# A change to a kernel

A Trainium2 kernel in Tile. Each change is traced through the code before it is run; then its result is given, and at the end why.

## The inputs

From the reference program:

~~~python
D_MODEL = 1024
BATCH = 1
SEQ = 256
DEPTH = 2
BLOCK = 128
EPS = 1e-6
ML_HEADS = 4
ML_HEAD_DIM = 128
ML_WIDTH = ML_HEADS * ML_HEAD_DIM
ML_CONV = 4
SG_GROUPS = 4
SG_GROUP_DIM = 128
SG_WIDTH = SG_GROUPS * SG_GROUP_DIM
FOX_HEADS = 4
FOX_HEAD_DIM = 128
FOX_WIDTH = FOX_HEADS * FOX_HEAD_DIM
DIFF_HEADS = 4
DIFF_QK_DIM = 64
DIFF_V_DIM = 128
DIFF_WIDTH = DIFF_HEADS * DIFF_V_DIM
ROPE_THETA = 500000.0
ROPE_DIMS = DIFF_QK_DIM // 4
D_FF = 2816
N_EXPERTS = 8
TOP_K = 2
D_FF_EXPERT = 3584
EVEN_SPLITS = (ML_WIDTH, ML_WIDTH, ML_WIDTH, ML_WIDTH, 2 * ML_HEADS, SG_WIDTH, SG_WIDTH)
ODD_SPLITS = (FOX_WIDTH, FOX_WIDTH, FOX_WIDTH, FOX_HEADS,
              DIFF_HEADS * 2 * DIFF_QK_DIM, DIFF_HEADS * 2 * DIFF_QK_DIM, DIFF_WIDTH)
EVEN_PROJ = sum(EVEN_SPLITS)
ODD_PROJ = sum(ODD_SPLITS)
kernel_name = "hybrid_mlstm_gmlp_fox_diff_moe"
~~~

The reference program's inputs, by name, type and shape:

~~~text
x: float32 [1, 256, 1024]
even_norm_mix: float32 [1, 1024]
even_w_in: float32 [1, 1024, 3080]
even_ml_conv_w: float32 [1, 4, 1024]
even_ml_conv_b: float32 [1, 1024]
even_ml_gate_b: float32 [1, 2, 4]
even_ml_norm_g: float32 [1, 512]
even_sg_norm_g: float32 [1, 512]
even_sg_w: float32 [1, 4, 128, 128]
even_sg_b: float32 [1, 4, 128]
even_w_out: float32 [1, 1024, 1024]
even_norm_ffn: float32 [1, 1024]
ffn_w_gate_up: float32 [1, 1024, 5632]
ffn_w_down: float32 [1, 2816, 1024]
odd_norm_mix: float32 [1, 1024]
odd_w_in: float32 [1, 1024, 3076]
odd_fox_f_b: float32 [1, 4]
odd_diff_lambda: float32 [1, 4, 64]
odd_diff_norm_g: float32 [1, 128]
odd_w_out: float32 [1, 1024, 1024]
odd_norm_ffn: float32 [1, 1024]
moe_w_router: float32 [1, 1024, 8]
moe_w_gate_up: float32 [1, 8, 1024, 7168]
moe_w_down: float32 [1, 8, 3584, 1024]
final_norm: float32 [1024]
~~~

## The kernel

This version passes the check below. Parts that the changes do not touch are left out, as marked.

~~~python
import math
from contextlib import ExitStack, contextmanager
import numpy as np
import concourse.bass as bass
import concourse.tile as tile
from concourse import mybir
from concourse._compat import with_exitstack
F32 = mybir.dt.float32
F32R = mybir.dt.float32r
BF16 = mybir.dt.bfloat16
I32 = mybir.dt.int32
AF = mybir.ActivationFunctionType
OP = mybir.AluOpType
AX = mybir.AxisListType
PSUM = bass.MemoryType.PSUM
D = 1024
S = 256
# ... lines 18 to 20 left out
NE = 8
DFE = 3584
NJ = DFE // 512
CAP = 128
WIDE = 3
NARROW = 64
PLACES = (0, 3, 1, 4, 2, 5, 6, 7)
ALONE = 3
# ... lines 29 to 35 left out
LOOKAHEAD = 2
LAMBDA_INIT = 0.8 - 0.6 * math.exp(-0.3 * 1)
C_NORM = 0
C_CONVW = 32
C_CONVB = 64
C_SGB = 72
C_MLG = 76
C_DNG = 80
C_GI = 81
C_GF = 82
C_FF = 83
C_COS = 84
C_SIN = 100
N_CONST = 116
@with_exitstack
# ... lines 51 to 57 stand in the diff
    raw_p = ctx.enter_context(tc.tile_pool(name="raw", bufs=1))
    pre_stack = ctx.enter_context(ExitStack())
    pre = pre_stack.enter_context(tc.tile_pool(name="pre", bufs=1, side="right"))
    ring = [(raw_p, f"raw{i}") for i in range(RAW_BUFS)]
    spare = [ring.pop() for _ in range(SPARE)]
    def more_slots(n):
        p = ctx.enter_context(tc.tile_pool(name=f"raw_{len(ring)}", bufs=1, reuse_waits="tile"))
        ring.extend((p, f"raw{len(ring)}") for _ in range(n))
    def take(shape, dt, keep=False):
        p, name = slot = ring.pop(0)
        if not keep:
# ... lines 69 to 79 stand in the diff
        hi = hl_p.tile([128, 1024], F32R, name="whi")
        p, name = spare[0]
        lo = p.tile([128, 1024], F32R, name=name)
        ring.append(spare.pop(0))
        spare.append(slot)
        n = 1024 // cuts
        for i in range(0, 1024, n):
            done = (ACT.activation(hi[:, i:i + n], r[:, i:i + n], AF.Copy),
                    DVE.tensor_sub(lo[:, i:i + n], r[:, i:i + n], hi[:, i:i + n].bitcast(F32)))
        return hi, lo, done
    def whole_block(src, k):
# ... lines 91 to 97 stand in the diff
    def split_block(src, k, after=None, loaded=None, cuts=1, log=None):
        tiles = []
        for h, raw in enumerate(loaded or [load(src[h]) for h in range(2)]):
            with behind(*(after[h] if after else ())):
                hi, lo, done = split(raw, cuts)
            n = 2048 // k
            for i in range(k // 2):
                tiles.append((hi[:, i * n:(i + 1) * n], lo[:, i * n:(i + 1) * n]))
        if log is not None:
            log.append(done)
        return tiles
    def mm3(o, a, b, first, last):
        PE.matmul(o, a[0], b[0], start=first, stop=False)
        PE.matmul(o, a[0], b[1], start=False, stop=False)
        return PE.matmul(o, a[1], b[0], start=False, stop=last)
    def mm64(o, half, a, b, first, last):
        return PE.matmul(o[64 * half:64 * half + 64], a, b, start=first, stop=last)
    def transpose(o, i, n=128):
        return PE.transpose(o, i, ident[:n, :n])
    def cols(pair, k, sl):
        return pair[0][:, k, sl], pair[1][:, k, sl]
    TS = (slice(0, 128), slice(128, 256))
    NS = (slice(0, 512), slice(512, 1024))
    cst = const.tile([128, N_CONST], F32, name="cst")
    ACT.dma_start(cst, cst_in)
    x_sb, x_slots = zip(*(take([128, D], F32, keep=True) for _ in range(2)))
    w0 = []
    for n in range(2):
        for t in range(2):
            SP.dma_start(x_sb[t][:, NS[n]], x_in[:, t, NS[n]])
        w0.append(load(ew_s[0][n]))
# ... lines 129 to 131 left out
    POOL.memset(ident, 0.0)
    POOL.affine_select(ident, ident, pattern=[[-1, 128]], base=0, channel_multiplier=1,
# ... lines 134 to 137 left out
    ACT.activation(mhalf, ones[:, :8], AF.Copy, scale=-0.5)
# ... lines 139 to 141 left out
    POOL.affine_select(sel, ones[:4, None, :128].to_broadcast([4, 4, 128]), pattern=[[-1, 4], [0, 128]], base=0,
                       channel_multiplier=1, compare_op=OP.is_equal, fill=0.0)
    def junk(n, pool=pre):
        return pool.tile([128, 512], BF16, name="junk")[:, :n]
    def rms_scale(pool, ss, n, name, w, gain=1.0):
        ms = pool.tile([128, w], F32, name=name + "_ms")
        DVE.tensor_scalar(ms, ss, 1.0 / n, EPS, op0=OP.mult, op1=OP.add)
        r = pool.tile([128, w], F32, name=name + "_r")
        POOL.tensor_tensor(r, ms, mhalf[:, :w], op=OP.pow)
        if gain != 1.0:
            r2 = pool.tile([128, w], F32, name=name + "_r2")
            DVE.tensor_scalar(r2, r, gain, None, op0=OP.mult)
            return r2
        return r
    def scale_split(p, g, dst, k0, t):
        f = pre.tile([128, 4, 128], F32, name="ssplit", bufs=2)
        scaled = DVE.tensor_mul(f, p, g[:, :, None].to_broadcast([128, 4, 128]))
        hi, lo = (d[:, k0:k0 + 4, TS[t]] for d in dst)
        return scaled, ACT.activation(hi, f, AF.Copy), DVE.tensor_sub(lo, f, hi.bitcast(F32))
    @contextmanager
    def behind(*instructions):
        with ExitStack() as st:
            for i in instructions:
                st.enter_context(tc.issue_after(i.ins))
            yield
    class Norm:
        def __init__(self, psum, idx):
            self.psum, self.idx, self.n = psum, idx, 0
            self.hT = (main.tile([128, 8, 256], F32R, name="hTh"), main.tile([128, 8, 256], F32R, name="hTl"))
            self.ss = pre.tile([128, 2, 2], F32, name="nss", bufs=2)
        def half(self, t, n, added=None, mm=None):
            self.added, self.n = added, self.n + 1
            if self.n < 4:
                self.turn(t, n)
        def turn(self, t, n):
            xs = x_sb[t][:, NS[n]]
            p = self.psum.tile([128, 4, 128], F32, name="wk")
            for k in range(4):
                transpose(p[:, k], xs[:, k * 128:(k + 1) * 128])
            c0 = C_NORM + 8 * self.idx + 4 * n
            self.last = scale_split(p, cst[:, c0:c0 + 4], self.hT, 4 * n, t)
            if (t, n) != (1, 0):
                self.square(t, n)
        def square(self, t, n):
            with behind(self.last[1]):
                ACT.activation(junk(512), x_sb[t][:, NS[n]], AF.Square, accum_out=self.ss[:, n, t:t + 1])
        def finish(self, *mm):
            with behind(*mm):
                self.turn(1, 1)
# ... lines 191 to 203 left out
    def split_T(psum, y, dst, k0, t, scale=None):
# ... lines 205 to 213 left out
    def proj_tok(hT, src0, src1, psum, t_outer=False):
        acc = [psum.tile([128, 512], F32, name="acc") for _ in range(2)]
        w = []
        for kg, src in enumerate((src0, src1)):
# ... lines 218 to 227 left out
    def proj_chan(hT, src, psum, tag="acc", mid=None, **kw):
# ... lines 229 to 245 left out
    def gate_proj(gw, hT, psum, mid=None):
# ... lines 247 to 255 left out
        ACT.activation(az, az, AF.Exp, scale=-1.0)
        ACT.activation(az, az, AF.Ln, bias=1.0)
        lf = pool.tile([n, 256], F32, name="lsf")
        DVE.tensor_scalar(lf, z, bias, 0.0, op0=OP.add, op1=OP.min)
        DVE.tensor_sub(lf, lf, az)
        return lf
    def x_add(acc, t, n):
        xs = x_sb[t][:, NS[n]]
        return DVE.tensor_add(xs, acc, xs)
    def out_proj(yT, src, psum, done):
# ... lines 266 to 273 left out
        for t in range(2):
            for n in range(2):
                for k in range(4, 8):
                    mm = mm3(acc[t][n], cols(yT, k, TS[t]), (w[k][0][:, NS[n]], w[k][1][:, NS[n]]), False, k == 7)
                with behind(*wait):
                    added = x_add(acc[t][n], t, n)
                wait = done(t, n, added, mm) or ()
    def even_mixer(psum, pool, nm):
# ... lines 282 to 332 left out
        ACT.activation(fl_r, fl_r, AF.Exp, scale=-1.0)
        va = [pool.tile([128, 4, 129], F32, name=f"va{t}") for t in range(2)]
        acc = proj_tok(hT, ew_t[0], ew_t[1], psum)
        for t in range(2):
            DVE.memset(va[t][:, :, 128:129], 1.0)
            ACT.activation(va[t][:, :, 0:128], acc[t].rearrange("p (h d) -> p h d", h=4), AF.Copy,
                           scale=nm.r[:, t:t + 1])
# ... lines 340 to 365 left out
        for hh in range(2):
# ... lines 367 to 371 left out
        for c in range(2):
# ... lines 373 to 379 left out
            for hh in range(2):
# ... lines 381 to 383 left out
                dst = nd[:, 2 * hh:2 * hh + 2]
# ... lines 385 to 409 left out
        POOL.affine_select(sgm, sgm, pattern=[[0, 4], [1, 128]], base=0, channel_multiplier=-1,
                           compare_op=OP.is_ge, fill=0.0)
# ... lines 412 to 449 left out
    def ffn(psum, pool, nm, done):
# ... lines 451 to 454 left out
        def up(p):
            a = (pool.tile([128, 2, 256], F32R, name="ah", bufs=3), pool.tile([128, 2, 256], F32R, name="al", bufs=3))
            gu = []
# ... lines 458 to 461 left out
            for i in range(2):
                g, u = gu.pop(0) if gu else proj_chan(hT, ff_gu[2 * p + i], psum, "wk")
                gs = pool.tile([128, 256], F32, name="gs", bufs=2)
# ... lines 465 to 467 left out
                at = pool.tile([128, 256], F32, name="at", bufs=2)
# ... lines 469 to 473 left out
        def down(p):
            w = split_block(ff_d[p], 2)
            a = acts.pop(p)
            for k in range(2):
                for t in range(2):
                    for n in range(2):
                        mm3(acc[t][n], cols(a, k, TS[t]), (w[k][0][:, NS[n]], w[k][1][:, NS[n]]),
                            p == 0 and k == 0, False)
# ... lines 482 to 499 left out
    def odd_mixer(psum, nm, release):
        hT = nm.hT
        stack = [ExitStack() for _ in range(3)]
        late, mid, pool = (st.enter_context(tc.tile_pool(name=n, bufs=1, side="right"))
# ... lines 504 to 509 left out
        after = [(nm.last[1], nm.added)]
# ... lines 511 to 667 left out
    class Router:
        def __init__(self, psum, pool, rt):
            self.psum, self.pool, self.rt, self.n = psum, pool, rt, 0
            self.slots = pool.tile([128, 2, 128], F32, name="slots")
            self.number_slots(0, 0)
            DVE.tensor_mul(wr, wr, cst[:, C_NORM + 24:C_NORM + 32, None].to_broadcast([128, 8, 8]))
            self.low = pool.tile([128, 8, 8], F32, name="low")
            POOL.affine_select(self.low, ones[:, None, :8].to_broadcast([128, 8, 8]), pattern=[[1, 8], [-1, 8]],
                               base=0, channel_multiplier=0, compare_op=OP.is_gt, fill=0.0)
            self.tri = rt.tile([128, 128], F32, name="tri")
            POOL.affine_select(self.tri, ones, pattern=[[1, 128]], base=0, channel_multiplier=-1,
                               compare_op=OP.is_gt, fill=0.0)
            self.hh = main.tile([128, 2, D], F32R, name="hTh")
            self.hl = main.tile([128, 2, D], F32R, name="hTl")
            self.gr = pool.tile([128, 2, 8, 2], F32, name="gr")
            self.selm = pool.tile([128, 2, 8], F32, name="selm")
            self.pos = pool.tile([128, 2, 8], F32, name="pos")
            self.ss = pool.tile([128, 2, 2], F32, name="rss")
            bank = psum.tile([128, 2, 128], F32, name="acc")
            self.spare, lp = bank[:, 1], bank[:, 0].rearrange("p (a b) -> p a b", b=8)
            self.lp, self.pp = [lp[:, t] for t in range(2)], lp[:, 2:4]
            self.lg = pool.tile([128, 2, 8], F32, name="rlg")
            self.iota = pool.tile([128, 8], F32, name="iota")
            POOL.iota(self.iota, pattern=[[1, 8]], base=0, channel_multiplier=0, allow_small_or_imprecise_dtypes=True)
            self.places = pool.tile([128, 8], F32, name="places")
            POOL.iota(self.places[:, 0:6], pattern=[[1, 3], [3, 2]], base=0, channel_multiplier=0,
                      allow_small_or_imprecise_dtypes=True)
            POOL.iota(self.places[:, 6:8], pattern=[[1, 2]], base=6, channel_multiplier=0,
                      allow_small_or_imprecise_dtypes=True)
        def half(self, t, n, added, mm):
# ... lines 698 to 708 left out
            else:
# ... lines 710 to 716 left out
                with behind(*self.copied):
                    self.logits(1, 0, a)
                    last = self.logits(1, 1, b)
# ... lines 720 to 726 left out
                with behind(last, filled):
                    last = self.busy(3)
                with behind(last):
                    last = self.position(1)
# ... lines 731 to 754 left out
        def split(self, t, n):
            xs = x_sb[t][:, NS[n]]
            with behind(self.copied[1]):
                ACT.activation(self.hh[:, t, NS[n]], xs, AF.Copy)
                self.squared = ACT.activation(junk(512, self.rt), xs, AF.Square, accum_out=self.ss[:, n, t:t + 1])
            self.split_done = DVE.tensor_sub(self.hl[:, t, NS[n]], xs, self.hh[:, t, NS[n]].bitcast(F32))
        def ranked(self, pool, out, v):
            other = v[:, None, :].to_broadcast([128, 8, 8])
            own = v[:, :, None].to_broadcast([128, 8, 8])
            gt = pool.tile([128, 8, 8], F32, name="gt", bufs=2)
            eq = pool.tile([128, 8, 8], F32, name="eq", bufs=2)
            DVE.tensor_tensor(eq, other, own, op=OP.is_equal)
            DVE.tensor_tensor(gt, other, own, op=OP.is_gt)
            DVE.tensor_mul(eq, eq, self.low)
            DVE.tensor_add(gt, gt, eq)
            DVE.reduce_sum(out, gt, axis=AX.X)
        def rank(self, t):
            rt, lg = self.rt, self.lg[:, t]
            DVE.tensor_copy(lg, self.lp[t])
            rank = rt.tile([128, 8], F32, name="rank", bufs=2)
            self.ranked(rt, rank, lg)
            return DVE.tensor_scalar(self.selm[:, t], rank, 1.5, None, op0=OP.is_lt)
        def position(self, t):
            pp = self.pp
            last = PE.matmul(pp[:, t], self.tri, self.selm[:, t], start=True, stop=t == 0)
            if t:
                last = PE.matmul(pp[:, t], ones[:, :128], self.selm[:, 0], start=False, stop=True)
            DVE.tensor_copy(self.pos[:, t], pp[:, t])
            return last
        def one_hot(self, i, t, oh=None):
            if oh is None:
                oh = self.pool.tile([128, 2, 128], F32R, name=f"oh{int(PLACES[i] >= WIDE)}", bufs=2)
            pos, selm = (self.pos, self.selm) if i == 0 else (self.pos_p, self.selm_p)
            self.marked = DVE.tensor_scalar(oh[:, t], self.slots[:, int(PLACES[i] >= WIDE)], pos[:, t, i:i + 1],
                                            selm[:, t, i:i + 1], op0=OP.is_equal, op1=OP.mult)
            return oh
        def gather(self, k, p, oh, t):
            for src in (self.hh, self.hl):
                i = PE.matmul(p, src[:, t, k * 128:(k + 1) * 128], oh[:, t, :p.shape[-1]],
                              start=t == 0 and src is self.hh, stop=t == 1 and src is self.hl)
            return i
        def gates(self):
            rt = self.pool
            s = rt.tile([128, 2], F32, name="rsum")
            DVE.tensor_add(s, self.ss[:, 0], self.ss[:, 1])
            r = rms_scale(rt, s, D, "r", 2)
            lg, lr = rt.tile([128, 2, 8], F32, name="rl2"), self.lg
            for t in range(2):
                DVE.tensor_scalar(lg[:, t], lr[:, t], r[:, t:t + 1], None, op0=OP.mult)
            mx = rt.tile([128, 2], F32, name="rmx")
            DVE.reduce_max(mx, lg, axis=AX.X)
            DVE.tensor_sub(lg, lg, mx[:, :, None].to_broadcast([128, 2, 8]))
            ACT.activation(lg, lg, AF.Exp)
            DVE.tensor_mul(lg, lg, self.selm)
            sm = rt.tile([128, 2], F32, name="rsm")
            DVE.reduce_sum(sm, lg, axis=AX.X)
            DVE.reciprocal(sm, sm)
            DVE.tensor_mul(lg, lg, sm[:, :, None].to_broadcast([128, 2, 8]))
            DVE.tensor_copy(self.gr[:, :, 0, 0], lg[:, :, 0])
            DVE.tensor_copy(self.gr[:, :, :, 1], r[:, :, None].to_broadcast([128, 2, 8]))
            self.gate = lg
        def order(self, psum):
            pool = self.pool
            p = psum.tile([128, 8], F32, name="tr")
            for t in range(2):
                PE.matmul(p, ones, self.selm[:, t], start=t == 0, stop=t == 1)
            n = pool.tile([128, 2, 8], F32, name="count")
            DVE.tensor_copy(n[:, 0], p)
            DVE.tensor_copy(n[:, 1], p)
            DVE.memset(n[:, 1, 0:1], 4.0 * S)
            rank = pool.tile([128, 8], F32, name="erank")
            self.ranked(pool, rank, n[:, 1])
            over = pool.tile([128, 8], F32, name="over")
            DVE.tensor_scalar(over, rank, WIDE - 0.5, float(CAP - NARROW), op0=OP.is_gt, op1=OP.mult)
            DVE.tensor_add(over, over, n[:, 0])
            most = pool.tile([128, 1], F32, name="most")
            DVE.reduce_max(most, over, axis=AX.X)
            self.full = pool.tile([128, 1], I32, name="full")
            DVE.tensor_copy(self.full, most)
            has = pool.tile([128, 8, 8], F32, name="has")
            DVE.tensor_tensor(has, rank[:, None, :].to_broadcast([128, 8, 8]),
                              self.places[:, :, None].to_broadcast([128, 8, 8]), op=OP.is_equal)
            pr = pool.tile([128, 8, 8], F32, name="gt", bufs=2)
            DVE.tensor_mul(pr, has, self.iota[:, None, :].to_broadcast([128, 8, 8]))
            idf = pool.tile([128, 8], F32, name="idf")
            DVE.reduce_sum(idf, pr, axis=AX.X)
            self.ids = pool.tile([128, 8], I32, name="ids")
            DVE.tensor_copy(self.ids, idf)
            self.pos_p = pool.tile([128, 2, 8], F32, name="pos_p")
            self.selm_p = pool.tile([128, 2, 8], F32, name="selm_p")
            for src, dst in ((self.pos, self.pos_p), (self.selm, self.selm_p), (self.gate, self.gr[:, :, :, 0])):
                for t in range(2):
                    pr = pool.tile([128, 8, 8], F32, name="gt", bufs=2)
                    DVE.tensor_mul(pr, has, src[:, t, None, :].to_broadcast([128, 8, 8]))
                    DVE.reduce_sum(dst[:, t], pr, axis=AX.X)
    def experts(psum, pool, rt, first=False):
        nonlocal x_sb
# ... lines 852 to 858 stand in the diff
            steps, rest = wide[:ALONE], wide[ALONE:]
            done = 0
            for n, step in enumerate(rest):
                upto = (n + 1) * (len(slim) - LAST) // len(rest)
# ... lines 863 to 868 stand in the diff
            if s < len(steps):
                i, j = steps[s]
                order = [(gu, kg) for gu in range(2) for kg in range(2)]
                if narrow[i]:
                    order = [(gu, kg) for kg in range(2) for gu in range(2)]
                blocks += [(i, moe_gu, (j, gu, kg), 4, narrow[i] or (first and s == 0)) for gu, kg in order]
# ... lines 875 to 901 stand in the diff
                OH[i] = rt.one_hot(i, t, rt.oh if t else None)
                rt.oh = OH[i]
        def gather(i, begun=()):
            n = NARROW if narrow[i] else 128
            if narrow[i]:
                turns = rows[1].index(i) % 2
                xt = [small[:, 512 * turns:512 * turns + 512].rearrange("p (k n) -> p k n", k=8)]
            else:
                both = main.tile([128, 8, 2, n], F32R, name="yTh")
                xt = [both[:, :, part] for part in range(2)]
                if begun:
                    xt.append(take([128, 8, n], F32))
            for k in range(8):
                if k < len(begun):
                    p = begun[k]
                else:
                    if k % 4 == 0 or k == len(begun):
                        bank = psum.tile([128, 4, n], F32, name="tr")
                    p = bank[:, k % 4]
                for t in range(1 if k < len(begun) else 0, 2):
                    rt.gather(k, p, OH[i], t)
# ... lines 923 to 932 stand in the diff
            p = psum.tile([128, 2], F32, name="tr")
            G[i] = pool.tile([128, 2], F32, name=f"gs{int(narrow[i])}", bufs=2)
            for t in range(2):
                PE.matmul(p, OH[i][:, t].bitcast(F32), rt.gr[:, t, i], start=t == 0, stop=t == 1)
            DVE.tensor_copy(G[i], p)
        def back(i):
            oh = OH.pop(i)
            p = psum.tile([128, 2, 128], F32, name="tr")
# ... lines 941 to 961 stand in the diff
                        kk = kg * 4 + k
                        if len(xt) > 2 and j == 0:
                            for c in range(2):
# ... lines 965 to 1039 stand in the diff
                y = take([128, 512], F32)
                ACT.activation(y, Y[i][0], AF.Copy, scale=g)
                return y
            y = [take([128, 2, 512], F32R) for _ in range(2)]
            for n in range(2):
                ACT.activation(y[n][:, 0], Y[i][n], AF.Copy, scale=g)
# ... lines 1046 to 1071 stand in the diff
        one_hot(0, 1 if first else 0)
        last = gather(0, rt.xp if first else ())
        if first:
# ... lines 1075 to 1112 stand in the diff
        xf = [tmp[:, NS[t]] for t in range(2)]
        o = [pool.tile([128, 512], F32, name=n) for n in ("ah", "al")]
        for t in range(2):
            ACT.activation(junk, x_sb[t][:, NS[0]], AF.Square, accum_out=ss[:, t, 0:1])
            DVE.tensor_scalar(ms[:, t:t + 1], ss[:, t, 0:1], 1.0 / D, EPS, op0=OP.mult, op1=OP.add)
            POOL.tensor_mul(xf[t], x_sb[t][:, NS[0]], fbc[:, NS[0]])
        ACT.activation(junk, x_sb[0][:, NS[1]], AF.Square, accum_out=ss[:, 0, 1:2])
        x1 = x_sb[1][:, NS[1]]
        last = DVE.scalar_tensor_tensor(o[1], x1, 1.0, x1, op0=OP.mult, op1=OP.mult, accum_out=ss[:, 1, 1:2])
        for t in range(2):
            POOL.tensor_scalar(ms[:, t:t + 1], ss[:, t, 1:2], 1.0 / D, ms[:, t:t + 1], op0=OP.mult, op1=OP.add)
            POOL.tensor_tensor(r[:, t:t + 1], ms[:, t:t + 1], mhalf[:, 0:1], op=OP.pow)
        for t in range(2):
            rows = out[t * 128:(t + 1) * 128]
            ACT.activation(xf[t], xf[t], AF.Copy, scale=r[:, t:t + 1])
            ACT.dma_start(rows[:, NS[0]], xf[t])
            with behind(last):
                DVE.scalar_tensor_tensor(o[t], x_sb[t][:, NS[1]], r[:, t:t + 1], fbc[:, NS[1]], op0=OP.mult, op1=OP.mult)
            SP.dma_start(rows[:, NS[1]], o[t])
    def release(stage):
        more_slots(SLOTS[stage])
    with tc.tile_pool(name="psA", bufs=4, space=PSUM) as psum:
        nm = Norm(psum, 0)
        nm.lasts = []
        for n in range(2):
            for t in range(2):
                nm.turn(t, n)
            nm.lasts.append(nm.last)
        nm.square(1, 0)
        with behind(*nm.last):
            nm.scales()
        with tc.tile_pool(name="even", bufs=1, side="right") as pool:
            yT = even_mixer(psum, pool, nm)
        nm = Norm(psum, 1)
        out_proj(yT, ew_o, psum, nm.half)
        with tc.tile_pool(name="ffn", bufs=1, side="right") as pool:
            nm2 = Norm(psum, 2)
            ffn(psum, pool, nm, nm2.half)
        yT = odd_mixer(psum, nm2, release)
        pre_stack.close()
        moe = ctx.enter_context(tc.tile_pool(name="moe", bufs=1, side="right"))
        with tc.tile_pool(name="rt", bufs=1, side="right") as rt_p:
            with behind(*nm2.last):
                rt = Router(psum, moe, rt_p)
            release(2)
            out_proj(yT, ow_o, psum, rt.half)
    ring.extend(x_slots)
# ... lines 1160 to 1166 stand in the diff
    experts(ps, ex, rt, True)
    final_norm(ps, ex, *fin)
    fullest = nc.values_load(rt.full[0:1, 0:1], min_val=0, max_val=S + CAP)
    with tc.If(fullest > CAP):
        experts(ps, ex, rt)
        final_norm(ps, ex, *fin)
def _k4(w):
    n = w.shape[1] // 512
    return w.reshape(2, 2, 2, 128, n, 512).transpose(4, 0, 1, 3, 2, 5).reshape(2 * n, 2, 128, 1024)
def _k8(w):
    n = w.shape[1] // 256
    return w.reshape(2, 4, 128, n, 256).transpose(3, 0, 2, 1, 4).reshape(n, 2, 128, 1024)
def _k2(w):
    return w.reshape(w.shape[0] // 256, 2, 128, 1024)
def _lay(i):
    f = np.float32
    a = {}
    a["x"] = i["x"].reshape(2, 128, D).transpose(1, 0, 2)
    cst = np.zeros((128, N_CONST), f)
    for n, name in enumerate(("even_norm_mix", "even_norm_ffn", "odd_norm_mix", "odd_norm_ffn")):
        cst[:, C_NORM + 8 * n:C_NORM + 8 * n + 8] = i[name].reshape(8, 128).T
    cst[:, C_CONVW:C_CONVW + 32] = i["even_ml_conv_w"].reshape(4, 8, 128).transpose(2, 1, 0).reshape(128, 32)
    cst[:, C_CONVB:C_CONVB + 8] = i["even_ml_conv_b"].reshape(8, 128).T
    cst[:, C_SGB:C_SGB + 4] = i["even_sg_b"].reshape(4, 128).T
    cst[:, C_MLG:C_MLG + 4] = i["even_ml_norm_g"].reshape(4, 128).T
    cst[:, C_DNG] = i["odd_diff_norm_g"].reshape(128)
    cst[0:4, C_GI] = i["even_ml_gate_b"][0, 0]
    cst[0:4, C_GF] = i["even_ml_gate_b"][0, 1]
    cst[0:4, C_FF] = i["odd_fox_f_b"][0]
    inv = f(500000.0) ** (-np.arange(8, dtype=f) / f(8))
    ang = np.arange(S, dtype=f)[:, None] * inv[None, :]
    cst[:, C_COS:C_COS + 16] = np.cos(ang).reshape(2, 128, 8).transpose(1, 0, 2).reshape(128, 16)
    cst[:, C_SIN:C_SIN + 16] = np.sin(ang).reshape(2, 128, 8).transpose(1, 0, 2).reshape(128, 16)
    a["cst"] = cst
# ... lines 1201 to 1208 left out
    a["fin"] = i["final_norm"].reshape(1, D)
# ... lines 1210 to 1212 left out
    a["ff_gu"] = _k8(i["ffn_w_gate_up"][0].reshape(D, 2, 22, 128).transpose(0, 2, 1, 3).reshape(D, 2 * DFF))
# ... lines 1214 to 1217 left out
    a["moe_gu"] = i["moe_w_gate_up"][0].reshape(NE, 2, 2, 2, 128, 2, NJ, 512).transpose(
        0, 6, 5, 1, 2, 4, 3, 7).reshape(NE, NJ, 2, 2, 2, 128, 1024)
    a["moe_d"] = i["moe_w_down"][0].reshape(NE, 14, 2, 128, 1024)
    return a
def kernel(**inputs):
# ... lines 1223 to 1227 left out
    arrays, args = {}, []
    for name, a in _lay({k: np.asarray(v) for k, v in inputs.items()}).items():
        a = np.ascontiguousarray(a)
        arrays[f"in_{name}_dram"] = a
        args.append(nc.dram_tensor(f"in_{name}_dram", a.shape, _mybir.dt.from_np(a.dtype), kind="ExternalInput").ap())
    args.append(nc.dram_tensor("out_0_dram", (S, D), _mybir.dt.from_np(np.dtype("float32")),
                               kind="ExternalOutput").ap())
    with _tile.TileContext(nc) as tc:
        body(tc, *args)
    r = _run(nc, [arrays], core_ids=[0])
    return r.results[0]["out_0_dram"].reshape(1, S, D)
~~~

## The check

Each version is built for the chip and then run in the instruction-level simulator with its race detector on. The run must end, and the outputs must be finite and agree with the reference within bounds. A version can fail by a data race, a semaphore race, a deadlock, NaN or inf, wrong values, a read of memory that it has not written, or a refusal by the build. The simulator fills memory that was never written with NaN and refuses most reads of bytes that still belong to an earlier tile. Tile gives a tile its slot at its first write; tiles of one tag take their slots in the order in which the code first writes them, while other ready work may be reordered; a deadlock over slots is found when the kernel is built.

## Change 1, to the kernel above

~~~diff
--- before.py
+++ after.py
@@ -51,7 +51,18 @@
 def body(ctx: ExitStack, tc: tile.TileContext, x_in, cst_in, lam_in, sgg_in, sgw_in, eg_in, fg_in, wr_in, fin_in,
          ew_s, ew_t, ew_o, ff_gu, ff_d, ow_s, ow_t, ow_o, moe_gu, moe_d, out):
     nc = tc.nc
-    PE, ACT, DVE, POOL, SP = nc.tensor, nc.scalar, nc.vector, nc.gpsimd, nc.sync
+    pinned = [False]
+    class Pin:
+        def __init__(self, engine):
+            self.on = engine
+        def __getattr__(self, name):
+            f = getattr(self.on, name)
+            def call(*args, **kw):
+                i = f(*args, **kw)
+                return tc.keep_in_program_order(i) if pinned[0] else i
+            return call if callable(f) else f
+    PE, ACT, DVE, POOL, SP = Pin(nc.tensor), Pin(nc.scalar), Pin(nc.vector), nc.gpsimd, nc.sync
+    issued = []
     const = ctx.enter_context(tc.tile_pool(name="const", bufs=1))
     main = ctx.enter_context(tc.tile_pool(name="main", bufs=1))
     hl_p = ctx.enter_context(tc.tile_pool(name="hl", bufs=HL_BUFS))
@@ -69,11 +80,14 @@
             ring.append(slot)
         r = p.tile(shape, dt, name=name)
         return (r, slot) if keep else r
+    def queue(dst, src):
+        i = SP.dma_start(dst, src)
+        issued.append(tc.keep_in_program_order(i) if pinned[0] else i)
     def load(*srcs):
         r, slot = take([128, 1024], F32, keep=True)
         n = 1024 // len(srcs)
         for i, src in enumerate(srcs):
-            SP.dma_start(r[:, i * n:(i + 1) * n], src)
+            queue(r[:, i * n:(i + 1) * n], src)
         return r, slot
     def split(half, cuts=1):
         r, slot = half
@@ -91,7 +105,7 @@
         tiles = []
         for h in range(2):
             r = take([128, 1024], F32)
-            SP.dma_start(r, src[h])
+            queue(r, src[h])
             n = 2048 // k
             tiles += [r[:, i * n:(i + 1) * n] for i in range(k // 2)]
         return tiles
@@ -852,7 +866,7 @@
         OH, G, X, ACTS, Y = {}, {}, {}, {}, {}
         narrow = [first and PLACES[i] >= WIDE for i in range(NE)]
         rows = [[i for i in range(NE) if narrow[i] == b] for b in (False, True)]
-        after = {i: k for row in rows for i, k in zip(row, row[1:])}
+        follows = {i: k for row in rows for i, k in zip(row, row[1:])}
         wide, slim = ([(i, j) for i in row for j in range(NJ)] for row in rows)
         steps = list(wide)
         if slim:
@@ -863,6 +877,7 @@
                 steps += slim[done:upto] + [step]
                 done = upto
             steps += slim[done:]
+        at_step = {step: n for n, step in enumerate(steps)}
         ids = {0: 0}
         blocks = []
         for s in range(len(steps) + 1):
@@ -875,27 +890,20 @@
             if s:
                 i, j = steps[s - 1]
                 blocks += [(i, moe_d, (2 * j + b,), 2, narrow[i]) for b in range(2)]
-        ready, log, used = [], [], []
-        def after_split(n):
-            i = len(used) + n - 1
-            return behind(*(log[i] if 0 <= i < len(log) else ()))
-        def prepare(**kw):
+        ready = []
+        def prepare():
             i, weights, at, k, whole = blocks.pop(0)
             if i not in ids:
-                ids[i] = nc.values_load(rt.ids[0:1, i:i + 1], engines=(SP.engine,), min_val=0, max_val=NE - 1)
+                with tc.issue_after(issued[-1].ins):
+                    ids[i] = nc.values_load(rt.ids[0:1, i:i + 1], engines=(SP.engine,), min_val=0, max_val=NE - 1)
             src = weights[(ids[i],) + at]
-            if whole:
-                log.append(())
-                ready.append((whole, whole_block(src, k)))
-            else:
-                ready.append((whole, split_block(src, k, log=log, **kw)))
+            ready.append((whole, whole_block(src, k) if whole else split_block(src, k)))
         def run_ahead():
             while blocks and (len(ready) <= LOOKAHEAD or
                               len(ready) <= WINDOW and sum(not w for w, _ in ready) <= LOOKAHEAD):
                 prepare()
         def next_block():
             run_ahead()
-            used.append(0)
             return ready.pop(0)[1]
         def one_hot(i, start=0):
             for t in range(start, 2):
@@ -923,10 +931,21 @@
                 g = cst[:, C_NORM + 24 + k:C_NORM + 25 + k]
                 if begun:
                     ACT.activation(xt[2][:, k], p, AF.Copy, scale=g)
-                last = ACT.activation(xt[0][:, k], p, AF.Copy, scale=g)
-                if not narrow[i]:
-                    last = DVE.scalar_tensor_tensor(xt[1][:, k], p, g, xt[0][:, k].bitcast(F32),
-                                                    op0=OP.mult, op1=OP.subtract)
+                    last = ACT.activation(xt[0][:, k], p, AF.Copy, scale=g)
+                    DVE.scalar_tensor_tensor(xt[1][:, k], p, g, xt[0][:, k].bitcast(F32),
+                                             op0=OP.mult, op1=OP.subtract)
+                elif k % 4 == 3:
+                    ks = slice(k - 3, k + 1)
+                    gs = cst[:, C_NORM + 24 + k - 3:C_NORM + 25 + k, None].to_broadcast([128, 4, n])
+                    if narrow[i]:
+                        last = DVE.tensor_mul(xt[0][:, ks], bank, gs)
+                    else:
+                        for kk in range(4):
+                            last = ACT.activation(xt[0][:, k - 3 + kk], bank[:, kk], AF.Copy,
+                                                  scale=cst[:, C_NORM + 21 + k + kk:C_NORM + 22 + k + kk])
+                        f = pool.tile([128, 4, n], F32, name="al")
+                        DVE.tensor_mul(f, bank, gs)
+                        DVE.tensor_sub(xt[1][:, ks], f, xt[0][:, ks].bitcast(F32))
             X[i] = xt
             return last
         def slot_scales(i):
@@ -941,21 +960,79 @@
             for t in range(2):
                 transpose(p[:, t], oh[:, t].bitcast(F32))
             ACT.activation(rt.ot[:, int(narrow[i])], p, AF.Copy)
-        def gate_up(i, j):
-            xt, ps = X[i], []
+        def residual():
+            rt.ot = take([128, 2, 2, 128], F32R, keep=True)[0]
+            x = [take([128, D], F32, keep=True)[0] for _ in range(2)]
+            for t in range(2):
+                for n in range(2):
+                    DVE.tensor_add(x[t][:, NS[n]], rt.hh[:, t, NS[n]].bitcast(F32), rt.hl[:, t, NS[n]].bitcast(F32))
+            return x
+        def scatter(i, y, t):
+            for n in range(2):
+                p = psum.tile([128, 512], F32, name="tr")
+                for part in range(2):
+                    PE.matmul(p, rt.ot[:, int(narrow[i]), t], y[n][:, part], start=part == 0, stop=part == 1)
+                x_add(p, t, n)
+        def scatter_narrow(i, y, t):
+            ot = rt.ot[:, int(narrow[i])].bitcast(F32)
+            ps = [psum.tile([128, 512], F32, name="gu" if t and (i, NJ - 1) == steps[-1] else "tr") for _ in range(2)]
+            for n in range(2):
+                rows = slice(64 * n, 64 * n + 64)
+                PE.matmul(ps[n], ot[rows, t], y[rows], start=True, stop=True)
+            for n in range(2):
+                x_add(ps[n], t, n)
+        def silu(i, j, p):
+            if narrow[i]:
+                ACTS[i, j] = at = small[:, 1024:1536]
+                ACT.activation(at[NARROW:], p[:NARROW], AF.Silu, scale=G[i][:NARROW, 1:2])
+            else:
+                ACTS[i, j] = at = pool.tile([128, 512], F32, name="at")
+                ACT.activation(at, p, AF.Silu, scale=G[i][:, 1:2])
+        def times_up(i, j, p):
+            at = ACTS[i, j]
+            if narrow[i]:
+                DVE.scalar_tensor_tensor(at[:NARROW], p[NARROW:], G[i][NARROW:, 1:2], at[NARROW:],
+                                         op0=OP.mult, op1=OP.mult)
+            else:
+                DVE.scalar_tensor_tensor(at, p, G[i][:, 1:2], at, op0=OP.mult, op1=OP.mult)
+        def turn(i, j):
+            at = ACTS[i, j]
+            n = NARROW if narrow[i] else 128
+            tp = psum.tile([128, 4, n], F32, name="tr")
+            for k in range(4):
+                transpose(tp[:, k], at[:n, k * 128:(k + 1) * 128], n)
+            if narrow[i]:
+                a = [small[:, 1536:1792].rearrange("p (k n) -> p k n", k=4)]
+                ACT.activation(a[0], tp, AF.Copy)
+            else:
+                a = [pool.tile([128, 4, n], F32R, name=name) for name in ("ah", "al")]
+                ACT.activation(a[0], tp, AF.Copy)
+                DVE.tensor_sub(a[1], tp, a[0].bitcast(F32))
+            ACTS[i, j] = a
+        def between(n):
+            if n:
+                turn(*steps[n - 1])
+            for f in plan.pop(n, ()):
+                f()
+        def gate_up(n):
+            i, j = steps[n]
+            xt = X[i]
             if narrow[i]:
                 p = psum.tile([128, 512], F32, name="gu")
-                ps.append(p)
                 for kg in range(2):
                     w = [next_block(), next_block()]
                     for k in range(4):
-                        kk = kg * 4 + k
                         for gu in range(2):
-                            mm64(p, gu, xt[0][:, kk], w[gu][k], kk == 0, kk == 7)
+                            mm64(p, gu, xt[0][:, 4 * kg + k], w[gu][k], kg == k == 0, kg == 1 and k == 3)
                     if kg == 0:
-                        do_late()
-            for gu in range(0 if narrow[i] else 2):
+                        between(n)
+                silu(i, j, p)
+                times_up(i, j, p)
+                return
+            ps = []
+            for gu in range(2):
                 p = psum.tile([128, 512], F32, name="gu")
+                ps.append(p)
                 for kg in range(2):
                     w = next_block()
                     for k in range(4):
@@ -965,75 +1042,37 @@
                                 mm64(p, c, xt[2][:, kk, 64 * c:64 * c + 64], w[k], kk == 0, kk == 7)
                         else:
                             mm3(p, cols(xt, kk, slice(0, 128)), w[k], kk == 0, kk == 7)
-                    if (gu, kg) == (0, 0):
-                        do_late()
-                ps.append(p)
-            if (i, j) == (0, 0):
-                late.append(lambda: (slot_scales(0), activate(i, j, ps), turn(i, j)))
-            else:
-                if j == 0:
-                    slot_scales(i)
-                activate(i, j, ps)
-        def activate(i, j, ps):
-            r = G[i][:, 1:2]
-            at = small[:, 1024:1536] if narrow[i] else pool.tile([128, 512], F32, name="at")
-            if narrow[i]:
-                p, lower, upper = ps[0], slice(0, NARROW), slice(NARROW, 128)
-                with after_split(0):
-                    ACT.activation(at[upper], p[lower], AF.Silu, scale=r[lower])
-                with after_split(1):
-                    DVE.scalar_tensor_tensor(at[lower], p[upper], r[upper], at[upper], op0=OP.mult, op1=OP.mult)
-            else:
-                with after_split(0):
-                    ACT.activation(at, ps[0], AF.Silu, scale=r)
-                with after_split(1):
-                    DVE.scalar_tensor_tensor(at, ps[1], r, at, op0=OP.mult, op1=OP.mult)
-            ACTS[i, j] = at
-        late = []
-        def do_late():
-            for f in late:
-                f()
-            late.clear()
-        def turn(i, j):
-            at = ACTS[i, j]
-            n = NARROW if narrow[i] else 128
-            tp = psum.tile([128, 4, n], F32, name="tr")
-            for k in range(4):
-                transpose(tp[:, k], at[:n, k * 128:(k + 1) * 128], n)
-            if narrow[i]:
-                a = [small[:, 1536:1792].rearrange("p (k n) -> p k n", k=4)]
-                with after_split(1):
-                    ACT.activation(a[0], tp, AF.Copy)
-            else:
-                a = [pool.tile([128, 4, n], F32R, name=name) for name in ("ah", "al")]
-                with after_split(1):
-                    ACT.activation(a[0], tp, AF.Copy)
-                    DVE.tensor_sub(a[1], tp, a[0].bitcast(F32))
-            ACTS[i, j] = a
-        def down(i, j):
+                if gu == 0:
+                    between(n)
+                    if n:
+                        silu(i, j, p)
+            if n == 0:
+                slot_scales(i)
+                silu(i, j, ps[0])
+            times_up(i, j, ps[1])
+        def down(n):
+            i, j = steps[n]
             if j == 0:
-                Y[i] = [psum.tile([128, 512], F32, name=f"dn{n}") for n in ((2,) if narrow[i] else (0, 1))]
+                Y[i] = [psum.tile([128, 512], F32, name=f"dn{c}") for c in ((2,) if narrow[i] else (0, 1))]
             a = ACTS.pop((i, j))
             last = j == NJ - 1
             for b in range(2):
                 w = next_block()
-                order = [(k, n) for k in range(2) for n in range(2)]
+                order = [(k, c) for k in range(2) for c in range(2)]
                 if last and b == 1 and not narrow[i]:
-                    order = [(k, n) for n in range(2) for k in range(2)]
-                for k, n in order:
+                    order = [(k, c) for c in range(2) for k in range(2)]
+                for k, c in order:
                     start, stop = j == 0 and b == 0 and k == 0, last and b == 1 and k == 1
                     if narrow[i]:
-                        mm64(Y[i][0], n, a[0][:, 2 * b + k], w[k][:, NS[n]], start, stop)
+                        mm64(Y[i][0], c, a[0][:, 2 * b + k], w[k][:, NS[c]], start, stop)
                     else:
-                        mm3(Y[i][n], cols(a, 2 * b + k, slice(0, 128)), (w[k][0][:, NS[n]], w[k][1][:, NS[n]]),
+                        mm3(Y[i][c], cols(a, 2 * b + k, slice(0, 128)), (w[k][0][:, NS[c]], w[k][1][:, NS[c]]),
                             start, stop)
             if last:
                 y = gated(i)
-                later = (lambda: scatter_narrow(i, y)) if narrow[i] else (lambda: scatter(i, y))
-                if (i, j) == steps[-1]:
-                    later()
-                else:
-                    late.append(later)
+                f = scatter_narrow if narrow[i] else scatter
+                for t in range(2):
+                    later(n + 2 + t, lambda t=t: f(i, y, t))
         def gated(i):
             g = G[i][:, 0:1]
             if narrow[i]:
@@ -1046,26 +1085,29 @@
                 DVE.scalar_tensor_tensor(y[n][:, 1], Y[i][n], g, y[n][:, 0].bitcast(F32),
                                          op0=OP.mult, op1=OP.subtract)
             return y
-        def scatter(i, y):
-            for n in range(2):
-                for t in range(2):
-                    p = psum.tile([128, 512], F32, name="tr")
-                    for part in range(2):
-                        PE.matmul(p, rt.ot[:, int(narrow[i]), t], y[n][:, part], start=part == 0, stop=part == 1)
-                    x_add(p, t, n)
-        def scatter_narrow(i, y):
-            ot = rt.ot[:, int(narrow[i])].bitcast(F32)
-            for t in range(2):
-                ps = [psum.tile([128, 512], F32, name="gu" if i == NE - 1 else "tr") for _ in range(2)]
-                for n in range(2):
-                    rows = slice(64 * n, 64 * n + 64)
-                    PE.matmul(ps[n], ot[rows, t], y[rows], start=True, stop=True)
-                for n in range(2):
-                    x_add(ps[n], t, n)
-        prev = None
+        plan, before = {}, {}
+        def later(n, f):
+            plan.setdefault(n, []).append(f)
+        def ranked():
+            rt.order(psum)
+        for row in rows:
+            for i in row:
+                if i in follows:
+                    nxt = follows[i]
+                    later(at_step[i, NJ - 4], lambda nxt=nxt: one_hot(nxt))
+                    begin = at_step[nxt, 0]
+                    n = at_step[i, NJ - 1] + (not narrow[i])
+                    (later if n < begin else lambda n, f: before.setdefault(begin, []).append(f))(
+                        n, lambda nxt=nxt: gather(nxt))
+                if at_step[i, 0]:
+                    later(at_step[i, 0], lambda i=i: slot_scales(i))
+                later(at_step[i, NJ - 2], lambda i=i: back(i))
         if first:
+            later(0, ranked)
+            later(1, lambda: one_hot(rows[1][0]))
+            later(ALONE - 1, lambda: gather(rows[1][0]))
             small = main.tile([128, 2048], F32, name="yTl")
-        if not first:
+        else:
             rt.number_slots(CAP, NARROW)
         for _ in range(4 if first else 1):
             prepare()
@@ -1075,38 +1117,29 @@
             with behind(last):
                 rt.gates()
                 run_ahead()
+        pinned[0] = True
         for n, (i, j) in enumerate(steps):
-            gate_up(i, j)
-            if first and n == 0:
-                rt.order(psum)
-            if first and n == 1:
-                one_hot(rows[1][0])
-            if first and n == ALONE - 1:
-                gather(rows[1][0])
+            for f in before.pop(n, ()):
+                f()
             if first and n == ALONE + 5:
-                rt.ot = take([128, 2, 2, 128], F32R, keep=True)[0]
-                x_sb = [take([128, D], F32, keep=True)[0] for _ in range(2)]
-                for t in range(2):
-                    for h in range(2):
-                        DVE.tensor_add(x_sb[t][:, NS[h]], rt.hh[:, t, NS[h]].bitcast(F32),
-                                       rt.hl[:, t, NS[h]].bitcast(F32))
+                x_sb = residual()
+            gate_up(n)
             if first and n == len(steps) - 2:
                 fin.extend(take([128, D], F32, keep=True)[0] for _ in range(2))
-                tc.keep_in_program_order(SP.dma_start(fin[0], fin_in.to_broadcast([128, D])))
-            if j == NJ - 2:
-                back(i)
-            if j == NJ - 3 and i in after:
-                one_hot(after[i])
-            if j == NJ - 1 and i in after:
-                gather(after[i])
-            if prev is not None:
-                down(*prev)
+                issued.append(tc.keep_in_program_order(SP.dma_start(fin[0], fin_in.to_broadcast([128, D]))))
             if n:
-                turn(i, j)
-            prev = (i, j)
-        down(*prev)
+                down(n - 1)
+        turn(*steps[-1])
+        for n in sorted(plan):
+            for f in plan.pop(n):
+                f()
+        down(len(steps) - 1)
+        pinned[0] = False
+        for n in sorted(plan):
+            for f in plan.pop(n):
+                f()
     def final_norm(psum, pool, fbc, tmp):
-        junk = psum.tile([128, 512], F32, name="gu")
+        junk = psum.tile([128, 512], F32, name="dn0")
         ss = pool.tile([128, 2, 2], F32, name="fss")
         ms = pool.tile([128, 2], F32, name="fms")
         r = pool.tile([128, 2], F32, name="fr")
@@ -1160,7 +1193,7 @@
     psum = ctx.enter_context(tc.tile_pool(name="psB", bufs=1, space=PSUM, reuse_waits="tile"))
     class Ps:
         def tile(self, shape, dt, name):
-            return psum.tile(shape, dt, name=name, bufs={"tr": 2, "gu": 3}.get(name, 1))
+            return psum.tile(shape, dt, name=name, bufs={"tr": 3, "gu": 2}.get(name, 1))
     ex = ctx.enter_context(tc.tile_pool(name="ex", bufs=1, side="right"))
     fin = []
     ps = Ps()
~~~

### Trace

1. Hunks in order.
 - Engines: PE, ACT, DVE become `Pin` wrappers; while `pinned[0]` is true each call passes through `tc.keep_in_program_order`. POOL and SP stay raw. `issued` collects weight DMAs.
 - `load`, `whole_block`: DMAs go through `queue`.
 - `after` becomes `follows`; `at_step` maps a step to its index; `prepare` loses `log` and issues `values_load` behind `issued[-1]`.
 - `gather`: a wide expert not begun early is scaled four columns at a time, through `f` of tag `al` in pool `ex`.
 - `gate_up`, `silu`, `times_up`, `turn`, `between`, `down`, `scatter`: reordered; deferred work sits in `plan` and `before`, keyed by step.
 - Loop: `pinned[0] = True` around the steps; leftovers run after it.
 - `final_norm`: junk moves from `gu` to `dn0`.
 - Banks: `tr` 2 to 3, `gu` 3 to 2.

2. Pin and builder calls. Does the wrapper lose anything? `call` returns what `keep_in_program_order` returns, and `tc.keep_in_program_order(SP.dma_start(...))` existed before. `engines=(SP.engine,)` uses the raw SP. `issued[-1]` exists at the first `values_load`, since expert 0 is in `ids = {0: 0}` and its blocks were queued first. Closed by `ids = {0: 0}`.

3. PSUM count. `tr` 3, `gu` 2, `dn0`, `dn1`, `dn2`: 8 banks, the whole of PSUM. A wide `[128, 4, 128]` F32 tile is 2048 bytes, one bank. It fits.

4. Gather arithmetic. At k = 3, `C_NORM + 24 + k - 3` to `C_NORM + 25 + k` gives columns 24 to 27. The ACT scale `C_NORM + 21 + k + kk` gives 24 + kk. At k = 7 the columns are 28 to 31. If `begun` is nonempty, every k takes the per-column branch, so a partly filled bank is never read whole. The VectorE multiply has one PSUM input, `bank`; `gs` lies in SBUF. The values hold.

5. Steps of the first pass. PLACES makes experts 0, 2, 4 wide and 1, 3, 5, 6, 7 narrow. `wide` has 21 steps, `slim` 35; three wide steps go first, leaving 18 in `rest`. `rest[3]` is (0, 6) and `rest[4]` is (2, 0). With M = 35 - LAST, `4*M//18` slim steps precede (0, 6), and those up to `5*M//18` lie between it and (2, 0). LAST is in the left-out lines. For M from 27 to 35, `4*M//18` is 6 or 7, and at least one slim step stands between.

6. When does `gather(2)` run? For a wide expert, `n = at_step[i, NJ - 1] + (not narrow[i])`, so n is the step just after (0, 6), smaller than `begin`; it goes in `plan[n]`. That step is narrow. Its `gate_up(n)` does two `next_block()` calls, multiplies kg 0, then `between(n)`. `between` first calls `turn(*steps[n - 1])`, that is turn(0, 6), then the plan entries.

7. The `al` tag at that point. `turn` writes `a = [... for name in ("ah", "al")]`. Pool `ex` has `bufs=1` and the calls give no other count, so `al` has one slot. That tile is read by `down(n - 1)`, called after `gate_up(n)` in the loop: `if n: down(n - 1)`. Then `gather(2)` writes `f = pool.tile([128, 4, n], F32, name="al")`. Its first write, `DVE.tensor_mul(f, bank, gs)`, needs the slot that is held until PE has finished `down(n - 1)`. Can PE get there without anything that DVE does after that multiply? DVE is pinned, so everything written later on DVE stands behind it.

8. PE between the gather and `down(n - 1)`. The gather's two banks take `tr` slots two and three; turn's `tp` holds the first. `tp` is freed by `ACT.activation(a[0], tp, ...)` and `DVE.tensor_sub(a[1], tp, ...)`, both ahead of the multiply. Bank A is freed only after `tensor_mul(f, ...)`, bank B only after the second one. So one further `tr` tile can be had before DVE moves.

9. Case `4*M//18 = 7` (M 32 to 35). Slim 7 is (3, 0), and n is its step. Slim steps 5 and 6, (1, 5) and (1, 6), come just before (0, 6). The row loops register `gather(2)`, then `slot_scales(3)` for `at_step[3, 0]`. With m the step of (1, 6), `down(m)` runs in iteration m + 1 and adds `scatter_narrow(1, t=0)` at `later(n + 2 + t, ...)`, so at m + 2, which is this n. `slot_scales(3)` takes tp's slot, and its `DVE.tensor_copy(G[i], p)` is behind the blocked multiply. `scatter_narrow` needs two more `tr` tiles: none is free. PE, pinned, stops at `PE.matmul(ps[n], ot[rows, t], ...)`, before kg 1 and before `down(n - 1)`.

10. Case `4*M//18 = 6` (M 27 to 31). Slim 6 is (1, 6), whose own step is n. Row 0 registers `gather(2)`, row 1 `gather(3)` at `at_step[1, 6] + 0`. `gather(3)` wants two `tr` banks. The first takes tp's slot; its reader `DVE.tensor_mul(xt[0][:, ks], bank, gs)` is behind the blocked multiply. The second bank finds nothing free. PE stops before `down(n - 1)`.

11. The cycle, both cases: DVE multiply into `f` waits for the `al` slot; the slot waits for PE's `down(0, 6)`; PE, in program order, waits for a `tr` slot; that slot waits for DVE work at or after the multiply. Could reordering break it? `pinned[0] = True` precedes the loop, and `rt.gather` and `x_add` use the same wrapped engines. The order is fixed.

12. Could the splits add another cycle? `down(n - 1)` needs two split blocks; whether both are issued ahead of the multiply depends on WINDOW, left out. It can only add to the fault.

13. Second pass, `first` false. There n equals `begin`, so the gather sits in `before[begin]`, ahead of `gate_up`; the latest `al` is from turn(n - 2), already read by `down(n - 2)`. That place closes by `before.pop(n, ())`. `yTh` is also free, its last reader being `gate_up(n - 1)`.

14. Other places. Junk on `dn0` follows the last wide `gated`, so the slot frees. Narrow `silu` writes `small[:, 1024:1536]` after the preceding `turn` read it in `between`. `scatter` appended for steps past the end is drained by the closing loops. No new fault.

15. Weighing: the slot cycle at the step after (0, 6) holds for LAST up to 8, with every engine pinned; smaller M is left open. It is met while the build assigns slots, ahead of any number. The forecast is a deadlock over `al` and `tr`.

Verdict before the run: it deadlocks (chance of passing: 10 in 100).

### Result

The version deadlocked.

~~~text
DeadlockException: Deadlock detected!
Tile al_6445 (needed by I-6446, InstTensorTensor from kernel.py::61) is waiting for a slot of tag 'al' (without tag= or offset=, a tile's tag is its name) of pool 'ex' (bufs=1); all of that tag's slots are held by al_6420.
Tile tr_6477 (needed by I-6479, InstMatmult from kernel.py::61) is waiting for a slot of tag 'tr' (without tag= or offset=, a tile's tag is its name) of pool 'psB' (bufs=3); all of that tag's slots are held by tr_6424, tr_6448, tr_6472.
Tile raw6_6684 (needed by I-6685, InstDMACopy from kernel.py::84) is waiting for a slot of tag 'raw6' (without tag= or offset=, a tile's tag is its name) of pool 'raw' (bufs=1); all of that tag's slots are held by raw6_6363.
If the tiles on a line above must be live at the same time, raise bufs= for their tag or give some of them another tag.
  line 1268, in kernel: with _tile.TileContext(nc) as tc:
~~~

## Trying a fix

Steps 7 to 9 found this cycle. al_6445, needed by I-6446, is `f`; al_6420 is turn(0, 6)'s. tr_6424 and tr_6448 are gather's banks, tr_6472 `slot_scales(3)`'s, tr_6477 `scatter_narrow`'s. raw6_6684 likely follows. First-pass `f` can use `at`, already read; second-pass `f` needs `al`.

~~~diff
--- before.py
+++ after.py
@@ -944,5 +944,5 @@
                             last = ACT.activation(xt[0][:, k - 3 + kk], bank[:, kk], AF.Copy,
                                                   scale=cst[:, C_NORM + 21 + k + kk:C_NORM + 22 + k + kk])
-                        f = pool.tile([128, 4, n], F32, name="al")
+                        f = pool.tile([128, 4, n], F32, name="at" if first else "al")
                         DVE.tensor_mul(f, bank, gs)
                         DVE.tensor_sub(xt[1][:, ks], f, xt[0][:, ks].bitcast(F32))
~~~

In the first pass, the transposes of `turn(*steps[n - 1])` release `at` before the gather, and the next `at` belongs to expert 2's `silu`. In the second pass `at` would be held by the preceding step, so `al` stays. Both tags have 2048 bytes per partition, so no space is added. A raw-slot cycle hidden behind the first fault remains possible, since the ring's size is left out; the order of uses makes a pass more likely. Chance of passing: 76 in 100.

The patched version passed the check.

The pass confirms the slot cycle through `f`, and that the raw6 wait was no separate fault; the patched version was not run on a chip. The patch cures the fault, keeps the whole change and adds no order: the multiply already waits for gather matmuls written after those transposes. "the next `at` belongs to expert 2's `silu`" holds only after the gather's second `f`. Another place is a tag of its own, if SBUF has room.

## Why change 1 failed

A tile takes the slot of a single-slot tag at its first write, once the last reader of the earlier tile has run; that reader must not stand, in pinned order, behind work that needs the new write. The message gives bufs=1 for `al`, and `pinned[0] = True` gives the fixed order on PE and DVE. Before the change, the gather wrote `xt[1]` straight from the bank with `DVE.scalar_tensor_tensor`, so it took no temporary.

On a chip. The build stops while the instructions are being ordered, so no program exists and nothing reaches a chip.

The trace in hindsight. Steps 7, 8, 9 and 11 decided it and hold. The count in step 9, M from 32 to 35, rests on the left-out LAST, and the printed ids fit that case. Step 10's case was not run. Step 15 is false in "with every engine pinned": `Pin` wraps PE, ACT and DVE only, POOL stays raw, and SP's weight loads are pinned through `queue`. The cycle needs only PE and DVE pinned. Step 2 took the return value of `tc.keep_in_program_order` on trust; the patched version still uses it and passes. Step 12's doubt about WINDOW showed no fault of its own: the patched version passes with the splits as they were.

To carry over. When a change adds a temporary under an existing single-slot tag and also pins engines to program order, find the last reader of that tag's current tile and check that it is written ahead of the new tile's first write, or that reaching it needs no work that waits, on any engine, for the new tile's first write. Repeat this for each pass that runs the same code: the tag that is free in one may be held in another.
